# A change to a kernel

A Trainium2 kernel in Tile. Each change is traced through the code before it is run; then its result is given, and at the end why.

## The reference

~~~python
import jax, jax.numpy as jnp
from jax import lax
import numpy as np
D_MODEL = 1024
BATCH = 1
SEQ = 1024
DEPTH = 1
POOL_WIDTH = 512
POOL_WINDOWS = (2, 4, 8, 16)
N_POOL_GROUPS = len(POOL_WINDOWS)
POOL_GROUP = POOL_WIDTH // N_POOL_GROUPS
N_Q_HEADS = 8
N_KV_HEADS = 2
HEAD_DIM = 64
Q_GROUP = N_Q_HEADS // N_KV_HEADS
Q_WIDTH = N_Q_HEADS * HEAD_DIM
KV_WIDTH = N_KV_HEADS * HEAD_DIM
WINDOW = 128
BLOCK = 128
N_BRANCHES = 2
IN_WIDTH = POOL_WIDTH + Q_WIDTH + 2 * KV_WIDTH + N_BRANCHES * D_MODEL
D_FF = ((8 * D_MODEL + 3 * 256 - 1) // (3 * 256)) * 256
EPS = 1e-6
kernel_name = "hybrid_pool_swa_gated_encoder"
def rms_norm(x, gain):
    xf = x.astype(jnp.float32)
    y = xf * lax.rsqrt(jnp.mean(xf * xf, axis=-1, keepdims=True) + EPS)
    return (y * gain.astype(jnp.float32)).astype(x.dtype)
def alibi_slopes():
    h = jnp.arange(1, N_Q_HEADS + 1, dtype=jnp.float32)
    return jnp.exp2(-8.0 * h / N_Q_HEADS)
def multiscale_pool(z, w_group, scale):
    B, S, _ = z.shape
    zf = z.astype(jnp.float32)
    cs = jnp.pad(jnp.cumsum(zf, axis=1), ((0, 0), (1, 0), (0, 0)))
    t = jnp.arange(S)
    outs = []
    for g, w in enumerate(POOL_WINDOWS):
        sl = slice(g * POOL_GROUP, (g + 1) * POOL_GROUP)
        lo = jnp.clip(t - w // 2, 0, S)
        hi = jnp.clip(t + w // 2, 0, S)
        csg = cs[..., sl]
        count = (hi - lo).astype(jnp.float32)[None, :, None]
        mean = (csg[:, hi] - csg[:, lo]) / count
        outs.append(mean - zf[..., sl])
    d = jnp.stack(outs, axis=2).astype(z.dtype)
    y = jnp.einsum("bsgc,gcd->bsgd", d, w_group).reshape(B, S, POOL_WIDTH)
    return y * scale
def band_blocks(t, nb):
    B = t.shape[0]
    t = jnp.pad(t, ((0, 0), (BLOCK, BLOCK), (0, 0), (0, 0)))
    t = t.reshape(B, nb + 2, BLOCK, N_KV_HEADS, HEAD_DIM)
    return jnp.concatenate([t[:, :-2], t[:, 1:-1], t[:, 2:]], axis=2)
def windowed_gqa(q, k, v, sink):
    B, S, _ = q.shape
    nb = S // BLOCK
    qb = (q * (HEAD_DIM ** -0.5)).reshape(B, nb, BLOCK, N_KV_HEADS, Q_GROUP, HEAD_DIM)
    kb = band_blocks(k.reshape(B, S, N_KV_HEADS, HEAD_DIM), nb)
    vb = band_blocks(v.reshape(B, S, N_KV_HEADS, HEAD_DIM), nb)
    scores = jnp.einsum("bnqhgd,bnkhd->bnhgqk", qb, kb).astype(jnp.float32)
    a = jnp.arange(BLOCK)[:, None]
    c = jnp.arange(3 * BLOCK)[None, :]
    absdist = jnp.abs(a - c + BLOCK)
    kpos = (jnp.arange(nb)[:, None] - 1) * BLOCK + jnp.arange(3 * BLOCK)[None, :]
    kvalid = (kpos >= 0) & (kpos < S)
    mask = (absdist <= WINDOW)[None, :, :] & kvalid[:, None, :]
    slopes = alibi_slopes().reshape(N_KV_HEADS, Q_GROUP)[:, :, None, None]
    scores = scores - slopes * absdist.astype(jnp.float32)
    scores = jnp.where(mask[None, :, None, None, :, :], scores, -jnp.inf)
    sink_l = sink.astype(jnp.float32).reshape(N_KV_HEADS, Q_GROUP)[:, :, None, None]
    m = jnp.maximum(jnp.max(scores, axis=-1, keepdims=True), sink_l)
    p = jnp.exp(scores - m)
    denom = jnp.sum(p, axis=-1, keepdims=True) + jnp.exp(sink_l - m)
    p = (p / denom).astype(v.dtype)
    out = jnp.einsum("bnhgqk,bnkhd->bnqhgd", p, vb)
    return out.reshape(B, S, Q_WIDTH)
def setup_inputs(seed: int = 0) -> dict:
    key = jax.random.key(seed)
    ks = jax.random.split(key, 16)
    f32 = jnp.float32
    def dense(k, shape, fan_in):
        return jax.random.normal(k, shape, f32) * (fan_in ** -0.5)
    def gain(k, shape):
        return 1.0 + 0.05 * jax.random.normal(k, shape, f32)
    return {
        "x": jax.random.normal(ks[0], (BATCH, SEQ, D_MODEL), f32),
        "norm_mix": gain(ks[1], (DEPTH, D_MODEL)),
        "w_in": dense(ks[2], (DEPTH, D_MODEL, IN_WIDTH), D_MODEL),
        "w_pool_group": dense(ks[3], (DEPTH, N_POOL_GROUPS, POOL_GROUP, POOL_GROUP), POOL_GROUP),
        "pool_scale": gain(ks[4], (DEPTH, POOL_WIDTH)),
        "sink": 0.5 * jax.random.normal(ks[5], (DEPTH, N_Q_HEADS), f32),
        "w_pool_branch": dense(ks[6], (DEPTH, POOL_WIDTH, D_MODEL), POOL_WIDTH),
        "w_attn_branch": dense(ks[7], (DEPTH, Q_WIDTH, D_MODEL), Q_WIDTH),
        "w_out": dense(ks[8], (DEPTH, D_MODEL, D_MODEL), D_MODEL),
        "norm_ffn": gain(ks[9], (DEPTH, D_MODEL)),
        "w_ffn_gate": dense(ks[10], (DEPTH, D_MODEL, D_FF), D_MODEL),
        "w_ffn_up": dense(ks[11], (DEPTH, D_MODEL, D_FF), D_MODEL),
        "w_ffn_down": dense(ks[12], (DEPTH, D_FF, D_MODEL), D_FF),
        "norm_final": gain(ks[13], (D_MODEL,)),
    }
def reference(x, norm_mix, w_in, w_pool_group, pool_scale, sink, w_pool_branch,
              w_attn_branch, w_out, norm_ffn, w_ffn_gate, w_ffn_up, w_ffn_down, norm_final):
    splits = [POOL_WIDTH,
              POOL_WIDTH + Q_WIDTH,
              POOL_WIDTH + Q_WIDTH + KV_WIDTH,
              POOL_WIDTH + Q_WIDTH + 2 * KV_WIDTH,
              POOL_WIDTH + Q_WIDTH + 2 * KV_WIDTH + D_MODEL]
    h = x
    for l in range(DEPTH):
        u = rms_norm(h, norm_mix[l])
        proj = u @ w_in[l]
        z_pool, q, k, v, g_pool, g_attn = jnp.split(proj, splits, axis=-1)
        y_pool = multiscale_pool(z_pool, w_pool_group[l], pool_scale[l]) @ w_pool_branch[l]
        y_attn = windowed_gqa(q, k, v, sink[l]) @ w_attn_branch[l]
        merged = jax.nn.sigmoid(g_pool) * y_pool + jax.nn.sigmoid(g_attn) * y_attn
        h = h + merged @ w_out[l]
        u = rms_norm(h, norm_ffn[l])
        h = h + (jax.nn.silu(u @ w_ffn_gate[l]) * (u @ w_ffn_up[l])) @ w_ffn_down[l]
    return rms_norm(h, norm_final)
_drawn_inputs = setup_inputs
def setup_inputs(seed=0):
    import zlib
    import numpy as np
    out = dict(_drawn_inputs(seed))
    spreads = {}
    factors = {'sink': 8.0}
    for name, (base, spread) in spreads.items():
        noise = np.random.default_rng([zlib.crc32(name.encode()), seed]).standard_normal(out[name].shape)
        drawn = base * np.exp(spread * noise) if base else spread * noise
        out[name] = __import__('jax').numpy.asarray(drawn.astype(out[name].dtype))
    for name, factor in factors.items():
        out[name] = (out[name] * factor).astype(out[name].dtype)
    return out
~~~

## The kernel

This version passes the check below. Parts that the changes do not touch are left out, as marked.

~~~python
from contextlib import ExitStack
import concourse.bass as bass
import concourse.tile as tile
from concourse import mybir
from concourse.masks import make_identity
from concourse._compat import with_exitstack
F32 = mybir.dt.float32
F32R = mybir.dt.float32r
I32 = mybir.dt.int32
AF = mybir.ActivationFunctionType
ALU = mybir.AluOpType
P = 128
S = 1024
D = 1024
KT = D // P
NT = S // P
HALF = 512
POOL_WINDOWS = (2, 4, 8, 16)
NH = 8
HD = 64
FF = 2816
NF = FF // P
EPS = 1e-6
NEG = -3.0e38
C_Q = 512
C_K = 1024
C_V = 1152
C_G = 1280
# ... lines 29 to 35 stand in the diff
    nc = tc.nc
    x, out = x[0], out[0]
    w_in, w_out = w_in[0], w_out[0]
    w_pb, w_ab = w_pool_branch[0], w_attn_branch[0]
    w_g, w_u, w_d = w_ffn_gate[0], w_ffn_up[0], w_ffn_down[0]
    const = ctx.enter_context(tc.tile_pool(name="const", bufs=1))
    wpool = ctx.enter_context(tc.tile_pool(name="wpool", bufs=1))
    psum = ctx.enter_context(tc.tile_pool(name="psum", bufs=8, space=bass.MemoryType.PSUM))
    dram = ctx.enter_context(tc.tile_pool(name="dram", bufs=1, space=bass.MemoryType.DRAM))
    h_dram = dram.tile([S, D], F32, name="h_dram")
    g_dram = dram.tile([2 * D, S], F32, name="g_dram")
    act_dram = dram.tile([SPILL * P, S], F32, name="act_dram")
    q_dram = dram.tile([2 * P, S], F32, name="q_dram")
    a_dram = dram.tile([512, S], F32, name="a_dram")
    p_dram = dram.tile([512, S], F32, name="p_dram")
# ... lines 51 to 54 left out
    def split(src, hi, lo, scale=None, eng=None):
        if scale is None:
            ins = nc.scalar.copy(out=hi, in_=src)
            (eng or nc.vector).tensor_tensor(out=lo, in0=src, in1=as32(hi), op=ALU.subtract)
        else:
            ins = nc.scalar.activation(out=hi, in_=src, func=AF.Copy, scale=scale)
            nc.vector.scalar_tensor_tensor(out=lo, in0=src, scalar=scale, in1=as32(hi),
                                           op0=ALU.mult, op1=ALU.subtract)
# ... lines 63 to 71 left out
    def split_chunk(src, eng=None):
        hi = wpool.tile([P, 512], F32R, tag="whi", bufs=4, name="whi")
        lo = wpool.tile([P, 512], F32R, tag="wlo", bufs=4, name="wlo")
        if len(src.shape) == 3:
            split(src, hi.rearrange("p (k c) -> p k c", c=P), lo.rearrange("p (k c) -> p k c", c=P), eng=eng)
        else:
            split(src, hi, lo, eng=eng)
        return hi, lo
    def ahead(n):
        for _ in range(n):
            if len(ready) < len(specs):
                ready.append(specs[len(ready)]())
    def weights():
        i = state["used"]
        if i == len(ready):
            ahead(1)
        state["used"] = i + 1
        got, ready[i] = ready[i], None
        return got
    ORDER = ("P1", "P2", "P5", "P6", "P7", "P3", "P4")
    A_OF = {"P1": "A11", "P2": "A12", "P3": "S4", "P4": "A22", "P5": "S1", "P6": "S2", "P7": "S3"}
    BANK = {"P1": "Z", "P2": "Z", "P5": "X", "P3": "X", "P7": "Y", "P4": "Y", "P6": "W"}
    blocks = {}
    def block_weights(w, c0, unit, prod, kind, eng):
        if (prod == "P2" and kind != "whole") or (prod == "P1" and kind == "early"):
            return split_chunk(load_cols(w, 0 if prod == "P1" else 4, c0, P), eng)
        if prod == ("P5" if kind == "early" else "P1"):
            both = [load_cols(w, 4 * i, c0) for i in range(2)]
            blocks[unit] = [[both[i][:, :, s * P:(s + 1) * P] for s in range(2)] for i in range(2)]
# ... lines 101 to 104 left out
        if prod == "P1":
            return split_chunk(b11)
        if prod == "P2":
            return split_chunk(b21)
        if prod == "P5":
            return split_chunk(less(b11, b12, b11))
        if prod == "P6":
            return split_chunk(less(b11, b22, b11))
        if prod == "P7":
            return split_chunk(less(b12, b22, b12))
        if prod == "P3":
            return split_chunk(b22)
        return split_chunk(less(b21, b21, b11))
    def queue_products(sequence, columns, kinds, eng_of=lambda unit: None):
        for unit, prod in sequence:
            specs.append(lambda unit=unit, prod=prod: block_weights(
                *columns(unit), unit, prod, kinds.get(unit, "whole"), eng_of(unit)))
    psb, sb = {}, {}
    def product(unit, prod, combos, tile_of, dest, result, cols=slice(0, HALF), w=None):
        wh, wl = w or weights()
        key = (unit, BANK[prod])
        opening = prod not in ("P2", "P3", "P4")
        if opening and key not in psb:
            psb[key] = bank(BANK[prod])
        ps = psb[key][:, cols]
        hi, lo = combos[A_OF[prod]]
        for k in range(4):
            c = slice(k * P, (k + 1) * P)
            for i, (wt, at) in enumerate(((wh, hi), (wh, lo), (wl, hi))):
                nc.tensor.matmul(ps, wt[:, c], at[:, k, cols], start=opening and k == 0 and i == 0,
                                 stop=k == 3 and i == 2, skip_group_check=not opening)
        add = dict(op=ALU.add)
# ... lines 137 to 140 left out
        elif prod == "P2":
            if cols.stop == HALF:
                result(unit, 0, 0, psb[key])
        elif prod == "P5":
            sb[unit, "s5"] = tile_of("s5", unit)
            nc.scalar.copy(out=sb[unit, "s5"], in_=ps)
        elif prod == "P6":
            nc.vector.tensor_tensor(out=sb[unit, "s1"], in0=ps, in1=sb[unit, "s1"], **add)
        elif prod == "P7":
            t = tile_of("t3", unit)
            nc.vector.tensor_tensor(out=t, in0=ps, in1=sb[unit, "s1"], **add)
            out = dest(unit, 1, 1) or t
            nc.gpsimd.tensor_tensor(out=out, in0=t, in1=sb[unit, "s5"], **add)
            result(unit, 1, 1, out)
        elif prod == "P3":
            out = dest(unit, 0, 1) or sb[unit, "s5"]
            nc.vector.tensor_tensor(out=out, in0=ps, in1=sb[unit, "s1"], **add)
            result(unit, 0, 1, out)
        else:
            out = dest(unit, 1, 0) or sb[unit, "s1"]
            nc.vector.tensor_tensor(out=out, in0=ps, in1=sb[unit, "s1"], **add)
            result(unit, 1, 0, out)
    def mm3(ps, wh, wl, xh, xl, first, last):
        nc.tensor.matmul(ps, wh, xh, start=first, stop=False)
        nc.tensor.matmul(ps, wh, xl, start=False, stop=False)
        nc.tensor.matmul(ps, wl, xh, start=False, stop=last)
    warm = const.tile([P, 1], F32, name="warm")
# ... lines 168 to 171 left out
    gain = const.tile([P, D], F32, name="gain_mix", tag="gain", bufs=1)
# ... lines 173 to 190 left out
    def half_of(half):
        return slice(half * HALF, (half + 1) * HALF)
# ... lines 193 to 206 left out
    big = tc.alloc_tile_pool(name="big", bufs=2, side="right")
    u_rest = tc.alloc_tile_pool(name="u_rest", bufs=1, side="right")
    combos = {}
    a1 = [big.tile([P, 8, HALF], F32R, tag="big", name="a1") for _ in range(2)]
    for i, name in enumerate(("A11", "A12")):
        combos[name] = tuple(t[:, 4 * i:4 * i + 4] for t in a1)
    for name in ("S1", "S2", "S3", "S4", "A22"):
        combos[name] = tuple(u_rest.tile([P, 4, HALF], F32R, name="%s_%s" % (name, p)) for p in ("hi", "lo"))
    st = tc.alloc_tile_pool(name="st", bufs=1, side="right")
    later = []
    def in_tile(tag, unit):
        pool = const if tag == "c11" else st if tag == "s1" else later[0]
        return pool.tile([P, HALF], F32, tag=tag, bufs={"s1": 4, "c11": 1}.get(tag, 2), name=tag)
    zt, qq, kkh, kkl = {}, {}, {}, {}
    vv = {}
    def in_dest(unit, row, col):
        if unit in ("z01", "z23"):
            g = 2 * (unit == "z23") + col
            return zt[g][:, PAD + row * HALF:PAD + (row + 1) * HALF]
        return None
    def in_result(unit, row, col, src):
        sl = half_of(row)
        if unit[0] == "g":
            j = 2 * unit[1] + col
            out = in_tile("c11", unit) if (row, col) == (0, 0) else src
            nc.scalar.activation(out=out, in_=src, func=AF.Sigmoid)
            nc.sync.dma_start(out=g_dram[j * P:(j + 1) * P, sl], in_=out)
        elif unit in ("z01", "z23"):
            if (row, col) == (0, 0):
                nc.scalar.copy(out=in_dest(unit, 0, 0), in_=src)
        elif unit == "q23":
            out = src
            if (row, col) == (0, 0):
                out = in_tile("c11", unit)
                nc.scalar.copy(out=out, in_=src)
            nc.gpsimd.dma_start(out=q_dram[col * P:(col + 1) * P, sl], in_=out)
        elif unit == "q01":
            use_q(col, sl, src)
        elif col == 0:
            use_k(sl, src)
        else:
            use_v(row, src)
    def use_k(sl, src):
        for g in range(2):
            own = slice(g * HD, (g + 1) * HD)
            other = slice((1 - g) * HD, (2 - g) * HD)
            nc.scalar.copy(out=kkh[g][own, sl], in_=src[own])
            nc.scalar.copy(out=kkh[g][other, sl], in_=src[own])
            for o in (own, other):
                nc.vector.tensor_tensor(out=kkl[g][o, sl], in0=src[own], in1=as32(kkh[g][own, sl]), op=ALU.subtract)
    def use_v(row, src):
        ps = bank("vtp")
        for i in range(4):
            nc.tensor.transpose(out=ps[:, i * P:(i + 1) * P], in_=src[:, i * P:(i + 1) * P], identity=ident)
# ... lines 261 to 263 left out
    def use_q(j, sl, src):
        for i in range(2):
            own = slice(i * HD, (i + 1) * HD)
            other = slice((1 - i) * HD, (2 - i) * HD)
            q = qq[2 * j + i]
            nc.scalar.activation(out=q[own, sl], in_=src[own], func=AF.Copy, scale=HD ** -0.5)
            nc.vector.scalar_tensor_tensor(out=q[other, sl], in0=src[own], scalar=HD ** -0.5,
                                           in1=as32(q[own, sl]), op0=ALU.mult, op1=ALU.subtract)
    def in_product(unit, prod, **kw):
        product(unit, prod, combos, in_tile, in_dest, in_result, **kw)
    xin = tc.alloc_tile_pool(name="xin", bufs=1)
    xts = []
    def load_x(t):
        xt = xin.tile([P, D], F32, tag="xt", bufs=3, name="xt")
        for cs in ((half_of(0), half_of(1)) if t == 0 else (slice(0, D),)):
            nc.sync.dma_start(out=xt[:, cs], in_=x[t * P:(t + 1) * P, cs])
        if t == 0:
            nc.sync.dma_start(out=gain, in_=norm_mix[0:1, :].partition_broadcast(P))
        xts.append(xt)
    u_first = []
    def block_columns(t, u):
        ts = slice((t % 4) * P, (t % 4 + 1) * P)
        def to(name, src):
            ps = bank("tp")
            for k in range(4):
                nc.tensor.transpose(out=ps[:, k * P:(k + 1) * P], in_=src[:, k * P:(k + 1) * P], identity=ident)
            hi, lo = combos[name]
            split(ps.rearrange("p (k c) -> p k c", c=P), hi[:, :, ts], lo[:, :, ts])
        if t < 4:
            to("A11", u[:, half_of(0)])
            to("A12", u[:, half_of(1)])
            u_first.append(u)
            return
        u1, u2 = u[:, half_of(0)], u[:, half_of(1)]
        f1, f2 = u_first[t - 4][:, half_of(0)], u_first[t - 4][:, half_of(1)]
# ... lines 299 to 301 left out
        s = xin.tile([P, HALF], F32, tag="s", bufs=2, name="s")
        to("S1", combine(s, u1, u2, ALU.add))
# ... lines 304 to 311 left out
    for t in range(NT):
        xt = xts[t]
        junk = xin.tile([P, D], F32, tag="junk", bufs=1, name="junk")
        ssq = xin.tile([P, 1], F32, tag="ssq", bufs=2, name="ssq")
        if t == 0:
            sq2 = xin.tile([P, 2], F32, name="sq2")
            for i in range(2):
                nc.scalar.activation(out=junk[:, half_of(i)], in_=xt[:, half_of(i)], func=AF.Square,
                                     accum_out=sq2[:, i:i + 1])
            nc.vector.tensor_tensor(out=ssq, in0=sq2[:, 0:1], in1=sq2[:, 1:2], op=ALU.add)
# ... lines 322 to 324 left out
        ut = xin.tile([P, D], F32, tag="ut", bufs=6, name="ut")
        for cs in ((half_of(0), half_of(1)) if t == 0 else (slice(0, D),)):
            nc.vector.scalar_tensor_tensor(out=ut[:, cs], in0=xt[:, cs], scalar=rstd, in1=gain[:, cs],
                                           op0=ALU.mult, op1=ALU.mult)
# ... lines 329 to 331 left out
        if t == 0:
            ahead(2)
            load_x(2)
            ahead(2)
            load_x(3)
        if t == 1:
            w_first = [weights() for _ in range(4)]
        if t in (1, 3):
            for i in range(4):
                in_product(*sequence[i], cols=slice((t - 1) * P, (t + 1) * P), w=w_first[i])
            if t == 3:
                ahead(3)
        if t >= 4:
            in_product(*sequence[t])
# ... lines 346 to 351 stand in the diff
    nc.vector.tensor_scalar(out=nsink, in0=sink_b, scalar1=-1.0, scalar2=None, op0=ALU.mult)
    wg_raw = zp.tile([P, 4, P], F32, name="wg_raw")
    nc.sync.dma_start(out=wg_raw, in_=w_pool_group[0].rearrange("g c d -> c g d"))
    wg_hi = zp.tile([P, 4, P], F32R, name="wg_hi")
    wg_lo = zp.tile([P, 4, P], F32R, name="wg_lo")
    split(wg_raw, wg_hi, wg_lo)
    edge_n = zp.tile([P, 4, 2, PAD], F32, name="edge_n")
    edge_i = zp.tile([P, 4, 2, PAD], I32, name="edge_i")
    nc.gpsimd.memset(edge_i, 1)
    for g, w in enumerate(POOL_WINDOWS):
        nc.gpsimd.iota(edge_i[:, g, 0, :w // 2], pattern=[[1, w // 2]], base=w // 2, channel_multiplier=0)
        if w > 2:
            nc.gpsimd.iota(edge_i[:, g, 1, :w // 2 - 1], pattern=[[-1, w // 2 - 1]], base=w - 1,
                           channel_multiplier=0)
    nc.vector.tensor_copy(out=edge_n, in_=edge_i)
    nc.vector.reciprocal(out=edge_n, in_=edge_n)
    def z_tile(g):
        zt[g] = z = zp.tile([P, S + 2 * PAD], F32, tag="z", bufs=3, name="z")
        nc.gpsimd.memset(z[:, :PAD], 0.0)
        nc.gpsimd.memset(z[:, PAD + S:], 0.0)
    def windows(g):
        win, z = POOL_WINDOWS[g], zt[g]
        cur, span, length = z, 1, S + 2 * PAD
# ... lines 375 to 383 stand in the diff
        for e, t0, n in ends:
            nc.vector.tensor_tensor(out=edge[:, e, :n], in0=cur[:, lo + t0:lo + t0 + n],
# ... lines 386 to 391 stand in the diff
        for e, t0, n in ends:
# ... lines 393 to 400 stand in the diff
            p = zp.tile([P, HALF], F32, tag="p", bufs=2, name="p")
# ... lines 402 to 414 stand in the diff
            for g in range(2):
                kkh[g] = att.tile([P, S], F32R, tag="kkh", bufs=2, name="kkh")
                kkl[g] = att.tile([P, S], F32R, tag="kkl", bufs=2, name="kkl")
            for h in range(4):
# ... lines 419 to 427 stand in the diff
            u_rest.release()
    def queue_maps(w):
        for j in range(0, KT, 2):
            box = {}
# ... lines 432 to 465 stand in the diff
        nc.sync.dma_start(out=raw, in_=q_dram[h * P:(h + 1) * P, :])
        for i in range(2):
            qq[4 + 2 * h + i] = (att2 if h == 0 else att).tile([P, S], F32R, tag="qq", bufs=2 if h == 0 else 4,
                                                             name="qq")
# ... lines 470 to 485 stand in the diff
        return bias
    def scores(g, n, bias):
        j0, j1 = max(0, n - 1), min(NT - 1, n + 1)
# ... lines 489 to 496 stand in the diff
            nc.tensor.matmul(ps[:, :W], q, kkh[g][:, keys], start=True, stop=False)
            nc.tensor.matmul(ps[:, :W], q, kkl[g][:, keys], start=False, stop=True)
# ... lines 499 to 509 stand in the diff
        nc.scalar.activation(out=se, in_=se, func=AF.Exp)
# ... lines 511 to 521 stand in the diff
        pt = []
        for jj in range(nj):
            ps = bank("pt")
            for i in range(4):
                nc.tensor.transpose(out=ps[:, i * P:(i + 1) * P], in_=s[:, i, jj * P:(jj + 1) * P],
                                    identity=ident)
            hi = sm.tile([P, 512], F32R, tag="pth", bufs=3, name="pth")
            lo = sm.tile([P, 512], F32R, tag="ptl", bufs=3, name="ptl")
            split(ps, hi, lo)
            pt.append((hi, lo))
        return pt
    def values(unit, pt):
        g, n, j0, nj, s = unit
        ps = bank("pv")
        for jj in range(nj):
# ... lines 537 to 601 stand in the diff
        raw = raw_tile()
        nc.sync.dma_start(out=raw, in_=w_out[k * P:(k + 1) * P, :])
        split(raw, *wo[k])
    gain2 = const.tile([P, D], F32, tag="gain", bufs=1, name="gain_ffn")
    nc.scalar.dma_start(out=gain2, in_=norm_ffn[0:1, :].partition_broadcast(P))
    def split_merged(t, parts=1):
        mh = wo_a.tile([P, KT, P], F32R, tag="mh", bufs=2, name="mh")
        ml = wo_a.tile([P, KT, P], F32R, tag="ml", bufs=2, name="ml")
        for i in range(parts):
# ... lines 611 to 629 stand in the diff
        xt = op.tile([P, D], F32, tag="xt", bufs=2, name="xt2")
        nc.sync.dma_start(out=xt, in_=x[t * P:(t + 1) * P, :])
        return xt
    def finish(u2, t):
        ts = slice((t % 4) * P, (t % 4 + 1) * P)
        def emit(b, pv):
            nc.scalar.copy(out=merged[t // 4][:, 4 * b:4 * b + 4, ts], in_=pv)
            if t < 4:
                hi, lo = combos["A1%d" % (b + 1)]
                split(pv, hi[:, :, ts], lo[:, :, ts])
        transposed(u2, emit)
    xt = load_x2(0)
    for k in range(WO_A, KT):
        prep_wo(k)
    pend = None
    for t in range(NT):
# ... lines 646 to 649 left out
        ps = [bank("wo0"), bank("wo1")]
        for k in range(KT):
            wh, wl = wo[k]
            for i, (mt, wt) in enumerate(((mh, wh), (mh, wl), (ml, wh))):
                for n in range(2):
                    nc.tensor.matmul(ps[n], mt[:, k], wt[:, half_of(n)],
                                     start=k == 0 and i == 0, stop=k == KT - 1 and i == 2)
        for n in range(2):
            nc.vector.tensor_tensor(out=hx[:, half_of(n)], in0=ps[n], in1=hx[:, half_of(n)], op=ALU.add)
        nc.gpsimd.dma_start(out=h_dram[t * P:(t + 1) * P, :], in_=hx)
        u2 = op.tile([P, D], F32, tag="u2", bufs=2, name="u2")
# ... lines 661 to 663 left out
        nc.vector.scalar_tensor_tensor(out=u2, in0=hx, scalar=rstd, in1=gain2, op0=ALU.mult, op1=ALU.mult)
        if pend is not None:
# ... lines 666 to 669 left out
    f_kinds = {("f",) + u: "early" for u in FU[:2 * EARLY]}
# ... lines 671 to 675 left out
    ahead(3)
    def u_block(name):
        for k in range(4):
            hi, lo = (t[:, k] for t in combos[name])
            a11, a12, a21, a22 = (merged[r][:, 4 * i + k] for r in range(2) for i in range(2))
            s = a22
            if name == "S1":
                nc.vector.tensor_tensor(out=s, in0=a21, in1=s, op=ALU.add)
# ... lines 684 to 690 left out
            split(s, hi, lo)
    DN_ORDER = ("P1", "P5", "P2", "P7", "P6", "P4", "P3")
# ... lines 693 to 695 left out
    def load_down(i, c, k, prod):
# ... lines 697 to 699 left out
        nc.sync.dma_start(out=raws[i, c, prod, k][:, :n],
                          in_=w_d[f * P:(f + n) * P, half_of(c)].rearrange("(f p) c -> p f c", p=P))
# ... lines 702 to 705 left out
    def down_operands(prod, k):
        (a11, a21), (a12, a22) = [[acts[ROWS[i][k]][:, half_of(r)] for r in range(2)] for i in range(2)]
# ... lines 708 to 710 left out
        elif prod == "P5":
            a = dn_pool[0].tile([P, HALF], F32, tag="s1", bufs=2, name="dn_s1")
            nc.vector.tensor_tensor(out=a, in0=a21, in1=a22, op=ALU.add)
# ... lines 714 to 717 left out
        elif prod == "P7":
# ... lines 719 to 722 left out
        elif prod == "P6":
            a, b = a21, a11
            nc.vector.tensor_tensor(out=a, in0=a22, in1=a, op=sub)
            nc.gpsimd.tensor_tensor(out=b, in0=b, in1=down_weights(0, 0, k, prod), op=ALU.add)
        elif prod == "P4":
# ... lines 728 to 732 left out
        if prod == "P1" and k < 2:
            return split_chunk(b) + split_chunk(a)
        ah = dn_pool[0].tile([P, HALF], F32R, tag="ah", bufs=4, name="ah")
        al = dn_pool[0].tile([P, HALF], F32R, tag="al", bufs=4, name="al")
        ins = split(a, ah, al)
        if prod == "P5" and 2 <= k < 2 + NT:
            with tc.issue_after(ins):
                nc.scalar.dma_start(out=o[k - 2], in_=h_dram[(k - 2) * P:(k - 1) * P, :])
        return split_chunk(b) + (ah, al)
    for prod in DN_ORDER:
        for k in range(NK):
            down.append(lambda prod=prod, k=k: down_operands(prod, k))
    kept = {}
    sig = {}
    early_tiles = {tag: early.tile([P, HALF], F32, name=tag) for tag in ("s1g", "s1u")}
    late_pools = []
    def ff_tile(tag, unit):
        if tag == "c11":
            return in_tile(tag, unit)
        tag += "gu"[unit[1]]
        if not late_pools:
            return early_tiles[tag]
        return late_pools[1].tile([P, HALF], F32, tag=tag, bufs=1 if tag[-1] == "u" else 2, name=tag)
    def open_late():
# ... lines 757 to 763 stand in the diff
    def ff_result(unit, row, col, src):
        m_, j = unit[1:]
        f = 2 * j + col
        if m_ == 0:
            out = ff_tile("c11", unit) if (row, col) == (0, 0) else src
            nc.scalar.activation(out=out, in_=src, func=AF.Silu)
            sig[j, row, col] = out
            return
        g = sig.pop((j, row, col))
        if f >= SPILL:
            i = (f - SPILL) // 4
            if i not in kept:
                kept[i] = big.tile([P, 4, S], F32, tag="big", name="act")
            nc.vector.tensor_tensor(out=kept[i][:, (f - SPILL) % 4, half_of(row)], in0=src, in1=g, op=ALU.mult)
        else:
            nc.vector.tensor_tensor(out=g, in0=src, in1=g, op=ALU.mult)
            nc.gpsimd.dma_start(out=act_dram[f * P:(f + 1) * P, half_of(row)], in_=g)
    made = set(("A11", "A12"))
    for unit, prod in f_seq:
# ... lines 783 to 788 left out
        if name not in made:
            u_block(name)
            made.add(name)
        product(unit, prod, combos, ff_tile, lambda *_: None, ff_result)
        ahead(1)
        if len(ready) == len(specs) and not raws:
            acts.update({SPILL + f: kept[f // 4][:, f % 4] for f in range(NF - SPILL)})
            for k in range(0, 8, 2):
                load_down(0, 0, k, "P1")
# ... lines 798 to 806 stand in the diff
        nc.sync.dma_start(out=t, in_=act_dram[f * P:(f + 2) * P, :].rearrange("(f p) q -> p f q", p=P))
        acts[f], acts[f + 1] = t[:, 0], t[:, 1]
        if f == 10:
            load_down(0, 0, 8, "P1")
            load_down(0, 0, 10, "P1")
    gain3 = const.tile([P, D], F32, tag="gain", bufs=1, name="gain_fin")
    nc.scalar.dma_start(out=gain3, in_=norm_final.rearrange("(o d) -> o d", o=1).partition_broadcast(P))
    dn = tc.alloc_tile_pool(name="dn", bufs=1)
    dn_pool.append(dn)
    specs += down[1:]
    ahead(2)
    o += [dn.tile([P, D], F32, tag="o", bufs=NT, name="o") for _ in range(NT)]
    ssq = dn.tile([P, 2, NT], F32, name="ssq3")
    def add_to(t, c, src, eng=None):
        (eng or nc.vector).tensor_tensor(out=o[t][:, half_of(c)], in0=src, in1=o[t][:, half_of(c)], op=ALU.add)
    def square(t, c):
        junk = dn.tile([P, HALF], F32, tag="junk", bufs=1, name="junk3")
        nc.scalar.activation(out=junk, in_=o[t][:, half_of(c)], func=AF.Square, accum_out=ssq[:, c, t:t + 1])
    def last_norm(t):
        tot = dn.tile([P, 1], F32, tag="tot", bufs=2, name="tot")
        nc.vector.tensor_tensor(out=tot, in0=ssq[:, 0, t:t + 1], in1=ssq[:, 1, t:t + 1], op=ALU.add)
        rstd = rstd_of(tot, dn)
        nc.scalar.activation(out=o[t][:, :HALF], in_=o[t][:, :HALF], func=AF.Copy, scale=rstd)
        nc.sync.dma_start(out=out[t * P:(t + 1) * P, :HALF], in_=o[t][:, :HALF])
        cs = half_of(1)
        nc.vector.scalar_tensor_tensor(out=o[t][:, cs], in0=o[t][:, cs], scalar=rstd, in1=gain3[:, cs],
                                       op0=ALU.mult, op1=ALU.mult)
        nc.gpsimd.dma_start(out=out[t * P:(t + 1) * P, cs], in_=o[t][:, cs])
    def use_gain(t):
        nc.gpsimd.tensor_tensor(out=o[t][:, :HALF], in0=o[t][:, :HALF], in1=gain3[:, :HALF], op=ALU.mult)
    s1 = [dn.tile([P, HALF], F32, name="p1_%d" % t) for t in range(4)]
    groups = {}
    def done(prod, t, ps):
        if prod == "P1":
            nc.scalar.copy(out=s1[t], in_=ps)
        elif prod == "P5":
# ... lines 843 to 848 left out
        elif prod == "P7":
            add_to(4 + t, 1, ps)
        elif prod == "P6":
            nc.vector.tensor_tensor(out=s1[t], in0=ps, in1=s1[t], op=ALU.add)
# ... lines 853 to 856 left out
        elif prod == "P4":
# ... lines 858 to 865 left out
    for prod in DN_ORDER:
        if prod == "P2":
            ps = groups["P1"]
        elif prod == "P4":
            ps = groups["P7"]
# ... lines 871 to 873 left out
        opening = prod not in ("P2", "P4")
        def accumulate(k, t, got):
            wh, wl, ah, al = got
            ts = slice(t * P, (t + 1) * P)
            for e, (at, wt) in enumerate(((ah, wh), (ah, wl), (al, wh))):
# ... lines 879 to 881 left out
        for k in range(NK - late):
            got = weights()
            for t in range(4):
                accumulate(k, t, got)
            ahead(1)
        tail = [weights() for _ in range(late)]
# ... lines 888 to 892 left out
        ahead(1)
# ... lines 894 to 896 left out
    dn.release()
    spilled.release()
    big.release()
_INS = ["x", "norm_mix", "w_in", "w_pool_group", "pool_scale", "sink", "w_pool_branch", "w_attn_branch", "w_out",
        "norm_ffn", "w_ffn_gate", "w_ffn_up", "w_ffn_down", "norm_final"]
_OUTS = [((1, S, D), "float32")]
def kernel(**inputs):
    import numpy as _np
    import concourse.bacc as _bacc
    import concourse.tile as _tile
    from concourse import mybir as _mybir
    from concourse.bass_utils import run_bass_kernel_spmd as _run
    nc = _bacc.Bacc("TRN2", target_bir_lowering=False, num_devices=1)
    arrays, args = {}, []
    for name in _INS:
        a = _np.ascontiguousarray(inputs[name])
        arrays[f"in_{name}_dram"] = a
        args.append(nc.dram_tensor(f"in_{name}_dram", a.shape, _mybir.dt.from_np(a.dtype), kind="ExternalInput").ap())
# ... lines 915 to 921 stand in the diff
    return got[0]
~~~

## The check

Each version is built for the chip and then run in the instruction-level simulator with its race detector on. The run must end, and the outputs must be finite and agree with the reference within bounds. A version can fail by a data race, a semaphore race, a deadlock, NaN or inf, wrong values, a read of memory that it has not written, or a refusal by the build. The simulator fills memory that was never written with NaN and refuses most reads of bytes that still belong to an earlier tile. Tile gives a tile its slot at its first write; tiles of one tag take their slots in the order in which the code first writes them, while other ready work may be reordered; a deadlock over slots is found when the kernel is built.

## Change 1, to the kernel above

~~~diff
--- before.py
+++ after.py
@@ -29,7 +29,11 @@
 PAD = 8
 SPILL = 14
 TAIL = 4
-POOL_STEPS = 13
+STEPS = (0, 0, 1, 1, 1, 1, 1, 1, 1, 1, 2, 2, 1, 1, 2, 2, 2, 2, 2)
+LAG = 3
+P_AT = 1
+BIAS_AT = 5
+POOL_HEADS = (2, 3)
 @with_exitstack
 def encoder_kernel(ctx, tc, x, norm_mix, w_in, w_pool_group, pool_scale, sink, w_pool_branch,
                    w_attn_branch, w_out, norm_ffn, w_ffn_gate, w_ffn_up, w_ffn_down, norm_final, out):
@@ -346,6 +350,14 @@
             ahead(1)
     xin.release()
     later.append(tc.alloc_tile_pool(name="st2", bufs=1, side="right"))
+    both = const.tile([P, D], F32, tag="gain", bufs=1, name="dist")
+    dist, far = both[:, :3 * P], both[:, 3 * P:6 * P]
+    dist_i = far.bitcast(I32)
+    nc.gpsimd.iota(dist_i, pattern=[[-1, 3 * P]], base=P, channel_multiplier=1)
+    nc.vector.tensor_copy(out=dist, in_=dist_i)
+    nc.vector.tensor_scalar(out=far, in0=dist, scalar1=-1.0, scalar2=None, op0=ALU.mult)
+    nc.vector.tensor_tensor(out=dist, in0=dist, in1=far, op=ALU.max)
+    nc.vector.tensor_scalar(out=far, in0=dist, scalar1=float(P), scalar2=NEG, op0=ALU.is_gt, op1=ALU.mult)
     zp = tc.alloc_tile_pool(name="zp", bufs=1)
     nc.sync.dma_start(out=sink_b, in_=sink[0:1, :].partition_broadcast(P))
     nc.sync.dma_start(out=psc, in_=pool_scale.rearrange("o (g p) -> p (o g)", p=P))
@@ -375,9 +387,10 @@
         while span < win:
             length -= span
             nxt = zp.tile([P, S + 2 * PAD], F32, tag="zs", bufs=2, name="zs")
-            nc.gpsimd.tensor_tensor(out=nxt[:, :length], in0=cur[:, :length], in1=cur[:, span:span + length],
+            nc.vector.tensor_tensor(out=nxt[:, :length], in0=cur[:, :length], in1=cur[:, span:span + length],
                                     op=ALU.add)
             cur, span = nxt, 2 * span
+            yield
         lo = PAD - win // 2
         ends = [(0, 0, win // 2)] + ([(1, S - win // 2 + 1, win // 2 - 1)] if win > 2 else [])
         edge = zp.tile([P, 2, PAD], F32, tag="edge", bufs=2, name="edge")
@@ -386,6 +399,7 @@
                                     in1=edge_n[:, g, e, :n], op=ALU.mult)
             nc.vector.tensor_tensor(out=edge[:, e, :n], in0=edge[:, e, :n],
                                     in1=z[:, PAD + t0:PAD + t0 + n], op=ALU.subtract)
+        yield
         d = cur[:, lo:lo + S]
         nc.vector.scalar_tensor_tensor(out=d, in0=d, scalar=1.0 / win, in1=z[:, PAD:PAD + S],
                                        op0=ALU.mult, op1=ALU.subtract)
@@ -393,8 +407,10 @@
             nc.vector.tensor_copy(out=d[:, t0:t0 + n], in_=edge[:, e, :n])
         d_hi = zp.tile([P, S], F32R, tag="d_hi", bufs=1, name="d_hi")
         d_lo = zp.tile([P, S], F32R, tag="d_lo", bufs=1, name="d_lo")
+        yield
         split(d, d_hi, d_lo)
         for half in range(2):
+            yield
             sl = half_of(half)
             ps = bank("gm")
             mm3(ps, wg_hi[:, g], wg_lo[:, g], d_hi[:, sl], d_lo[:, sl], True, True)
@@ -402,13 +418,19 @@
             nc.scalar.activation(out=p, in_=ps, func=AF.Copy, scale=psc[:, g:g + 1])
             nc.gpsimd.dma_start(out=p_dram[g * P:(g + 1) * P, sl], in_=p)
     att = None
+    jobs = []
     for i, (unit, prod) in enumerate(sequence):
         if i < NT:
             continue
         if prod == "P1" and unit in ("z01", "z23"):
             z_tile(2 * (unit == "z23"))
             z_tile(2 * (unit == "z23") + 1)
+        if jobs and next(jobs[0], "end") == "end":
+            jobs.pop(0)
         if prod == "P1" and unit == "kv":
+            for job in jobs:
+                for _ in job:
+                    pass
             zp.release()
             att = tc.alloc_tile_pool(name="att", bufs=1)
             vv[0] = att.tile([P, NT, 2, 2, HD], F32R, name="vv")
@@ -419,9 +441,9 @@
                 qq[h] = att.tile([P, S], F32R, tag="qq", bufs=4, name="qq")
         in_product(unit, prod)
         ahead(1)
-        for g, after in enumerate((("z01", "P4"), ("z23", "P5"), ("z23", "P4"), (("g", 4), "P7"))):
+        for g, after in enumerate((("z01", "P4"), ("z01", "P4"), ("z23", "P4"), ("z23", "P4"))):
             if (unit, prod) == after:
-                windows(g)
+                jobs.append(windows(g))
         if (unit, prod) == sequence[-len(deferred) - 1]:
             later[0].release()
             st.release()
@@ -432,34 +454,33 @@
             def chunk(j, s, box=box):
                 if s == 0:
                     box["r"] = load_cols(w, 0, j * P)
-                return split_chunk(box["r"][:, :, s * P:(s + 1) * P], nc.gpsimd if w is w_pb else None)
+                return split_chunk(box["r"][:, :, s * P:(s + 1) * P], nc.gpsimd)
             for s in range(2):
                 specs.append(lambda j=j, s=s, chunk=chunk: chunk(j, s))
     queue_maps(w_pb)
-    queue_maps(w_ab)
+    for _ in range(2):
+        queue_maps(w_ab)
     pp = tc.alloc_tile_pool(name="pp", bufs=1, side="right")
     merged = []
     def halves(pool, names):
         return [pool.tile([P, 4, S], F32R, name=n) for n in names]
-    def load_branch(src, hi, lo):
-        for h in range(2):
+    def load_branch(src, hi, lo, halves_=(0, 1)):
+        for h in halves_:
             for t in (0, 2):
                 raw = raw_tile().rearrange("p (t q) -> p t q", t=2)
                 nc.sync.dma_start(out=raw, in_=src[t * P:(t + 2) * P, half_of(h)].rearrange("(t p) q -> p t q", p=P))
                 split(raw, hi[:, t:t + 2, half_of(h)], lo[:, t:t + 2, half_of(h)])
-    def load_gate(pool, j):
-        gt = pool.tile([P, S], F32, tag="sg", bufs=2, name="sg")
-        nc.sync.dma_start(out=gt, in_=g_dram[j * P:(j + 1) * P, :])
+    def load_gate(pool, j, half):
+        gt = pool.tile([P, HALF], F32, tag="sg", bufs=4, name="sg")
+        nc.sync.dma_start(out=gt, in_=g_dram[j * P:(j + 1) * P, half_of(half)])
         return gt
-    def branch(j, half, w, hi, lo, gt):
-        sl = half_of(half)
+    def branch(w, hi, lo, sl):
         ps = bank("br")
         for k in range(4):
             c = slice(k * P, (k + 1) * P)
             mm3(ps, w[0][:, c], w[1][:, c], hi[:, k, sl], lo[:, k, sl], k == 0, k == 3)
         return ps
     p_hi, p_lo = halves(pp, ("p_hi", "p_lo"))
-    load_branch(p_dram, p_hi, p_lo)
     att2 = tc.alloc_tile_pool(name="att2", bufs=1)
     def load_q(h):
         raw = raw_tile()
@@ -470,16 +491,8 @@
         for half in range(2):
             use_q(2 + h, half_of(half), raw[:, half_of(half)])
     sm = tc.alloc_tile_pool(name="sm", bufs=1)
-    dist_i = sm.tile([P, 3 * P], I32, name="dist_i")
-    nc.gpsimd.iota(dist_i, pattern=[[-1, 3 * P]], base=P, channel_multiplier=1)
-    dist = sm.tile([P, 3 * P], F32, name="dist")
-    nc.vector.tensor_copy(out=dist, in_=dist_i)
-    far = sm.tile([P, 3 * P], F32, name="far")
-    nc.vector.tensor_scalar(out=far, in0=dist, scalar1=-1.0, scalar2=None, op0=ALU.mult)
-    nc.vector.tensor_tensor(out=dist, in0=dist, in1=far, op=ALU.max)
-    nc.vector.tensor_scalar(out=far, in0=dist, scalar1=float(P), scalar2=NEG, op0=ALU.is_gt, op1=ALU.mult)
     def bias_of(g):
-        bias = sm.tile([P, 4, 3 * P], F32, tag="bias", bufs=1, name="bias")
+        bias = sm.tile([P, 4, 3 * P], F32, tag="bias", bufs=2, name="bias")
         for i in range(4):
             nc.vector.scalar_tensor_tensor(out=bias[:, i], in0=dist, scalar=-(2.0 ** -(4 * g + i + 1)), in1=far,
                                            op0=ALU.mult, op1=ALU.add)
@@ -489,8 +502,8 @@
         nj = j1 - j0 + 1
         W, c0 = nj * P, (j0 - n + 1) * P
         keys = slice(j0 * P, j0 * P + W)
-        s = sm.tile([P, 4, 3 * P], F32, tag="s", bufs=2, name="s")
-        mx = sm.tile([P, 4], F32, tag="mx", bufs=2, name="mx")
+        s = sm.tile([P, 4, 3 * P], F32, tag="s", bufs=3, name="s")
+        mx = sm.tile([P, 4], F32, tag="mx", bufs=3, name="mx")
         for i in range(4):
             ps = bank("sc")
             q = qq[4 * g + i][:, n * P:(n + 1) * P]
@@ -499,11 +512,11 @@
             nc.vector.tensor_tensor_reduce(out=s[:, i, :W], in0=ps[:, :W], in1=bias[:, i, c0:c0 + W], scale=1.0,
                                            scalar=NEG, op0=ALU.add, op1=ALU.max, accum_out=mx[:, i:i + 1])
         hs = slice(4 * g, 4 * g + 4)
-        negm = sm.tile([P, 4], F32, tag="negm", bufs=2, name="negm")
+        negm = sm.tile([P, 4], F32, tag="negm", bufs=3, name="negm")
         nc.vector.scalar_tensor_tensor(out=negm, in0=mx, scalar=-1.0, in1=nsink[:, hs], op0=ALU.mult, op1=ALU.min)
-        se = sm.tile([P, 4], F32, tag="se", bufs=2, name="se")
+        se = sm.tile([P, 4], F32, tag="se", bufs=3, name="se")
         nc.vector.tensor_tensor(out=se, in0=negm, in1=sink_b[:, hs], op=ALU.add)
-        den = sm.tile([P, 4], F32, tag="den", bufs=2, name="den")
+        den = sm.tile([P, 4], F32, tag="den", bufs=3, name="den")
         for i in range(4):
             nc.scalar.activation(out=s[:, i, :W], in_=s[:, i, :W], func=AF.Exp, bias=negm[:, i:i + 1],
                                  accum_out=den[:, i:i + 1])
@@ -511,11 +524,8 @@
         nc.vector.tensor_tensor(out=den, in0=den, in1=se, op=ALU.add)
         nc.vector.reciprocal(out=den, in_=den)
         for i in range(4):
-            if i == 1:
-                nc.scalar.activation(out=s[:, i, :W], in_=s[:, i, :W], func=AF.Copy, scale=den[:, i:i + 1])
-            else:
-                (nc.gpsimd if i > 1 else nc.vector).tensor_scalar(
-                    out=s[:, i, :W], in0=s[:, i, :W], scalar1=den[:, i:i + 1], scalar2=None, op0=ALU.mult)
+            (nc.gpsimd if i in POOL_HEADS else nc.vector).tensor_scalar(
+                out=s[:, i, :W], in0=s[:, i, :W], scalar1=den[:, i:i + 1], scalar2=None, op0=ALU.mult)
         return g, n, j0, nj, s
     def probs(unit):
         g, n, j0, nj, s = unit
@@ -537,65 +547,74 @@
             v = vv[0][:, j0 + jj, g].rearrange("p a d -> p (a d)")
             nc.tensor.matmul(ps, v, pt[jj][0], start=jj == 0, stop=False)
             nc.tensor.matmul(ps, v, pt[jj][1], start=False, stop=jj == nj - 1)
-        low = sm.tile([HD, 512], F32, tag="low", bufs=1, name="low")
+        low = in_tile("c11", None)[:HD]
         nc.scalar.copy(out=low, in_=ps[HD:])
         at = sm.tile([P, 2, P], F32, tag="at", bufs=2, name="at")
         a = ps[:HD].rearrange("p (t b q) -> p t b q", t=2, b=2)
         b = low.rearrange("p (t b q) -> p t b q", t=2, b=2)
         for o in range(2):
             nc.vector.tensor_tensor(out=at[o * HD:(o + 1) * HD], in0=a[:, :, o], in1=b[:, :, o], op=ALU.add)
-        nc.gpsimd.dma_start(
+        nc.sync.dma_start(
             out=a_dram[2 * g * P:(2 * g + 2) * P, n * P:(n + 1) * P].rearrange("(t p) q -> p t q", p=P), in_=at)
     units = [(g, n) for g in range(2) for n in range(NT)]
-    pool_steps = [(j, half) for j in range(KT) for half in range(2)]
-    pb, pg = {}, {}
-    def pool_step():
-        if not pool_steps:
-            return
-        j, half = pool_steps.pop(0)
-        if half == 0:
-            pb[j], pg[j] = weights(), load_gate(pp, j)
-        if not merged:
-            merged.extend(big.tile([P, KT, HALF], F32, tag="big", name="merged") for _ in range(2))
-        ps = branch(j, half, pb[j], p_hi, p_lo, pg[j])
-        nc.vector.tensor_tensor(out=merged[half][:, j], in0=ps, in1=pg[j][:, half_of(half)], op=ALU.mult)
-        if half == 1:
+    pool_steps = [(0, j, half) for j in range(KT) for half in range(2)]
+    pool_steps += [(1, j, half) for half in range(2) for j in range(KT)]
+    held, brs = {}, []
+    def branch_step():
+        b, j, half = pool_steps.pop(0)
+        sl = half_of(half)
+        if b == 0:
+            if half == 0:
+                held["w"] = weights()
+            pool, hi, lo = pp, p_hi, p_lo
+            if not merged:
+                merged.extend(big.tile([P, KT, HALF], F32, tag="big", name="merged") for _ in range(2))
+        else:
+            if not brs:
+                pp.release()
+                brs.append(tc.alloc_tile_pool(name="br", bufs=1, side="right"))
+                brs.extend(halves(brs[0], ("a_hi", "a_lo")))
+            if j == 0:
+                load_branch(a_dram, *brs[1:], (half,))
+            held["w"] = weights()
+            pool, hi, lo = brs
+        gt = load_gate(pool, b * KT + j, half)
+        ps = branch(held["w"], hi, lo, sl)
+        if b == 0:
+            nc.vector.tensor_tensor(out=merged[half][:, j], in0=ps, in1=gt, op=ALU.mult)
+        else:
+            nc.vector.tensor_tensor(out=gt, in0=ps, in1=gt, op=ALU.mult)
+            nc.gpsimd.tensor_tensor(out=merged[half][:, j], in0=merged[half][:, j], in1=gt, op=ALU.add)
+        if b == 1 or half == 1:
             ahead(1)
-    scored, valued, bias = [], [], None
-    for i in range(len(units) + 2):
-        if valued:
+    scored, valued, biases = [], [], []
+    for i in range(len(units) + LAG):
+        if i == P_AT:
+            load_branch(p_dram, p_hi, p_lo)
+        if len(scored) >= LAG or (scored and i >= len(units)):
+            u = scored.pop(0)
+            valued.append((u, probs(u)))
+        if len(valued) > 1 or (valued and i >= len(units)):
             values(*valued.pop(0))
+        for _ in range(STEPS[i]):
+            branch_step()
         if i < len(units):
             g, n = units[i]
-            if n == 0:
-                bias = bias_of(g)
-                if g == 0:
-                    load_q(0)
-                else:
-                    load_q(1)
-            scored.append(scores(g, n, bias))
-        if (i + 1) * POOL_STEPS // len(units) > i * POOL_STEPS // len(units) or i >= len(units):
-            pool_step()
-        if len(scored) > 1 or i >= len(units):
-            if scored:
-                u = scored.pop(0)
-                valued.append((u, probs(u)))
+            if i in (0, BIAS_AT):
+                biases.append(bias_of(len(biases)))
+            if i in (4, 8):
+                load_q(i // 4 - 1)
+            scored.append(scores(g, n, biases[g]))
     while valued:
         values(*valued.pop(0))
     sm.release()
     att2.release()
     att.release()
-    br = tc.alloc_tile_pool(name="br", bufs=1)
-    a_hi, a_lo = halves(br, ("a_hi", "a_lo"))
-    load_branch(a_dram, a_hi, a_lo)
-    while pool_steps:
-        pool_step()
-    pp.release()
-    first = tc.alloc_tile_pool(name="first", bufs=1, side="right")
+    first = tc.alloc_tile_pool(name="first", bufs=1)
     combos = {}
     for name in ("A11", "A12"):
         combos[name] = tuple(first.tile([P, 4, HALF], F32R, name="%s_%s" % (name, s)) for s in ("hi", "lo"))
-    wo_a = tc.alloc_tile_pool(name="wo_a", bufs=1, side="right")
+    wo_a = tc.alloc_tile_pool(name="wo_a", bufs=1)
     WO_A = 2
     wo = [tuple(wo_a.tile([P, D], F32R, name="wo%d_%s" % (k, s)) for s in ("hi", "lo")) for k in range(WO_A)]
     def prep_wo(k):
@@ -611,19 +630,13 @@
             ks = slice(i * KT // parts, (i + 1) * KT // parts)
             split(merged[t // 4][:, ks, (t % 4) * P:(t % 4 + 1) * P], mh[:, ks], ml[:, ks])
         return mh, ml
-    for j in range(KT):
-        wa, gt = weights(), load_gate(br, KT + j)
-        for half in range(2):
-            sl = half_of(half)
-            ps = branch(j, half, wa, a_hi, a_lo, gt)
-            nc.vector.tensor_tensor(out=gt[:, sl], in0=ps, in1=gt[:, sl], op=ALU.mult)
-            nc.gpsimd.tensor_tensor(out=merged[half][:, j], in0=merged[half][:, j], in1=gt[:, sl], op=ALU.add)
-        ahead(1)
-        if j >= KT - WO_A:
-            prep_wo(j - KT + WO_A)
+    while pool_steps:
+        if len(pool_steps) in (4, 2):
+            prep_wo(2 - len(pool_steps) // 2)
+        branch_step()
     m = split_merged(0, 2)
-    br.release()
-    early = tc.alloc_tile_pool(name="early", bufs=1)
+    brs[0].release()
+    early = tc.alloc_tile_pool(name="early", bufs=1, side="right")
     op = tc.alloc_tile_pool(name="op", bufs=1)
     wo += [tuple(op.tile([P, D], F32R, name="wo%d_%s" % (k, s)) for s in ("hi", "lo")) for k in range(WO_A, KT)]
     def load_x2(t):
@@ -757,7 +770,7 @@
         finish(*pend)
         op.release()
         wo_a.release()
-        second = tc.alloc_tile_pool(name="second", bufs=1, side="right")
+        second = tc.alloc_tile_pool(name="second", bufs=1)
         for name in ("S1", "S2", "S3", "S4", "A22"):
             combos[name] = tuple(second.tile([P, 4, HALF], F32R, name="%s_%s" % (name, s)) for s in ("hi", "lo"))
         late_pools.extend((second, tc.alloc_tile_pool(name="ff", bufs=1)))
@@ -798,9 +811,9 @@
         if (unit, prod) == f_seq[-1]:
             specs.append(down[0])
     late_pools[1].release()
-    early.release()
     late_pools[0].release()
     first.release()
+    early.release()
     spilled = tc.alloc_tile_pool(name="spilled", bufs=1, side="right")
     for f in [12, 10] + list(range(0, 10, 2)):
         t = spilled.tile([P, 2, S], F32, name="act%d" % f)
@@ -915,7 +928,7 @@
     for i, (shape, dtype) in enumerate(_OUTS):
         dt = _mybir.dt.from_np(_np.dtype(dtype))
         args.append(nc.dram_tensor(f"out_{i}_dram", shape, dt, kind="ExternalOutput").ap())
-    with _tile.TileContext(nc) as tc:
+    with _tile.TileContext(nc, schedule_with_timeline_sim=True) as tc:
         encoder_kernel(tc, *args)
     r = _run(nc, [arrays], core_ids=[0])
     got = tuple(r.results[0][f"out_{i}_dram"] for i in range(len(_OUTS)))
~~~

### Trace

1. Hunks in order.
   - Constants: `STEPS`, `LAG`, `P_AT`, `BIAS_AT`, `POOL_HEADS`.
   - `dist`/`far` move into a const tile of tag "gain".
   - `windows` becomes a generator, with its doubling adds on VectorE and four jobs started at new points.
   - `queue_maps(w_ab)` runs twice and its subtracts go to GpSimd.
   - `load_branch` takes a list of halves; `load_gate` gives a half tile, tag "sg", 4 bufs.
   - `sm` changes: bias 2 bufs; s, mx, negm, se, den 3; `low` moves to c11.
   - The `at` store goes to the sync queue.
   - One loop interleaves scores, probs, values and both branches.
   - `pp` is released early and `br` goes to the right. `first`, `wo_a` and `second` go left, `early` right, and the releases are reordered.
   - `TileContext` gets `schedule_with_timeline_sim=True`.

2. `both` has tag "gain", bufs=1. Its first write (the iota) comes after the last reader of `gain` in the t loop, and its last readers are in `bias_of`, at i=0 and i=5. `gain2` is written after those. Columns 0:384 and 384:768 fit in 1024. `dist_i = far.bitcast(I32)` is copied to `dist` before `far` is overwritten through the same tile, so tracked accesses order it. The values p - c + 128 are as before.

3. Generator trips for g=0 (win 2): the first next does one add, the second the edges, the third `d`, the fourth the split, the fifth and sixth one half each. Does each piece get emitted? `next(jobs[0], "end")` advances only the head job, and before `zp.release()` every remaining job is drained. A partly consumed generator continues correctly in `for _ in job`. The removed trigger `("g", 4), "P7"` preceded the release of `zp`, and the z jobs start at P4 of their units, when both rows and both columns are written.

4. Tag "z" has 3 slots and four tiles. `z_tile(3)` is emitted at z23 P1, perhaps while `windows(0)` is unfinished (the sequence order is left out). Can that close a cycle? The memset of z3 waits for z0's release. The last access of z0 is the third trip, `in1=z[:, PAD:PAD + S]`. It needs z01's products, a "zs" slot and `edge_n`, but no PSUM bank and nothing of z3. The trips up to that access are VectorE work, while the waiting memset is on GpSimd. Each window's zs chain alternates two slots whose readers come before the reuse. Window 1 starts its zs after the split of window 0. No cycle appears.

5. The doubling add on VectorE reads two SBUF views with the same start partition and writes another tile, so there is no overlap between input and output. Both are F32, which is legal.

6. The `STEPS` count is 19 entries = 16 + 3. The sum is 8 + 4 + 2 + 10 = 24. `pool_steps` has 16 + 16 = 32, so eight remain, `(1, j, 1)`. The final `while` calls `prep_wo(0)` at length 4 and `prep_wo(1)` at length 2, which are exactly the WO_A = 2 entries.

7. The weights: b=0 takes 8, at half 0, and runs `ahead(1)` at half 1. b=1 takes 16, each with `ahead(1)`. The specs are 8 from `w_pb` and 2 x 8 from `w_ab`, in j order per half. That agrees with `for half in range(2) for j in range(KT)`. The next specs belong to the FFN, so no unit gets a wrong weight. The GpSimd subtract reads the SBUF raw and hi tiles, with no PSUM operand.

8. Attention pipeline. At i=0,1,2 only scores are appended. At i=3 probs(0) runs; at i=4 probs(1), then values(0). In general iteration i emits values(i-4). At i=15, values(11) is emitted, then steps 17 and 18. Step 17 is `(1, 0, 0)`, which loads half 0 of `a_dram`: tokens 0..511, all 512 rows. Those rows need units g=0 n=0..3 and g=1 n=0..3, index 11 being the last. It is written just before, and the DRAM tile is tracked. Half 1 is loaded at the first remaining step, after `while valued` has emitted values(15). At i=16, 17, 18 the values are 12, 13, 14, so nothing is skipped.

9. Slots across probs and values: probs(new) now precedes values(old), with pth/ptl at 3 slots and nj up to 3. Does the split of the new unit wait for something that waits for it? The copy into pth needs the old unit's pv matmuls. Those need the old pth (already written) and one bank. The new transposes hold at most 3 of 8 banks. Earlier banks (sc, br, the previous pv) drain through `s`, `mx`, `merged`, `gt`, `low` and `at`, none of which needs new pth. The PE can reach the pv matmuls behind the transposes, so even in strict emission order this progresses.

10. Tag s, 3 slots: scores(3) at i=3 needs s of unit 0, whose transposes are emitted at i=3 before it. mx, negm, se and den have the same lag or shorter lives. The bias tiles: bias_of(1) at i=5 takes the second slot, and `biases[g]` is first read with g=1 at i=8.

11. `load_q(0)` at i=4 fills qq[4], qq[5] from att2. `load_q(1)` at i=8 takes two slots of att's qq, freed by qq[0] and qq[1]. The last readers are in scores(0,7) at i=7. scores(1,0) follows the load at i=8. `load_branch(p_dram)` at i=1 precedes the first branch step at i=2.

12. `low = in_tile("c11", None)[:HD]` is 64 x 512 on partitions 0..63, as the old tile was. The sum takes one PSUM operand and one SBUF operand. c11 has one slot; the earlier writers are finished in code order, and each `low` is read by the two adds before the next one.

13. Pool stacks.
    - Right: big, pp; pp released, br; br released, early; early released, spilled.
    - Left: att, att2, sm are released in reverse; then first, wo_a, op; op and wo_a released; second, ff; release ff, second, first; then dn.

    Every release is at the top of its side. `pp.release()` comes at step 17, after p_hi's last use in step 16.

14. Space: `br` has 32 KiB of halves plus 4 x 2 KiB gates, as `pp` had. `sm` grows by 6144 (bias) and 6144 (s), and loses 4608 (dist, far, dist_i) and 2048 (low): about +5.5 KiB. The raw tile count in `wpool` is left out, so the total cannot be formed. The later phases hold the same pools on other sides.

15. The `at` store on sync is a same-dtype F32 copy, which HWDGE allows. The Trainium skill demands a completion wait before a DMA reads what another wrote; `a_dram` is a tracked tile, so that wait is generated. `merged` is updated on GpSimd from SBUF only. Head 1's scaling on VectorE with a [P,1] `den` is legal.

16. Weighing: no fault is found. The riskiest new access is the early read of half 0 of `a_dram` at i=15, closed by `values(*valued.pop(0))` standing before the `branch_step()` loop with unit 11. Left as risks are the 5.5 KiB growth in a phase whose total is not visible, and the new scheduler option together with slot order. The forecast is a pass.

Verdict before the run: it passes the check (chance of passing: 79 in 100).

### Result

The version passed the check.

## Why change 1 passed

A near version produced NaN or inf:

~~~text
NonfiniteError: a_dram_70 has 32768 nan elements, 25%
~~~

From that version to this one:

~~~diff
--- before.py
+++ after.py
@@ -31,5 +31,5 @@
 TAIL = 4
 STEPS = (0, 0, 1, 1, 1, 1, 1, 1, 1, 1, 2, 2, 1, 1, 2, 2, 2, 2, 2)
-LAG = 2
+LAG = 3
 P_AT = 1
 BIAS_AT = 5
@@ -592,5 +592,5 @@
         if i == P_AT:
             load_branch(p_dram, p_hi, p_lo)
-        if len(scored) > LAG or (scored and i >= len(units)):
+        if len(scored) >= LAG or (scored and i >= len(units)):
             u = scored.pop(0)
             valued.append((u, probs(u)))
~~~

The code decides this. The pipeline most easily breaks in its drain. Each trip of `for i in range(len(units) + LAG)` starts probs for at most one unit. `while valued` afterwards empties `valued` but never looks at `scored`.

With `len(scored) >= LAG` and LAG 3, unit 0 leaves `scored` at i=3. Units 13, 14 and 15 remain before i=16, and the trips i=16, 17, 18 take them. `while valued` then emits values(15). All 16 units are stored before the last eight steps call `load_branch(a_dram, *brs[1:], (half,))` for half 1.

The near version tests `len(scored) > LAG` with LAG 2, so it also first pops at i=3, but its loop has only 18 trips. Trips 16 and 17 take units 13 and 14. Unit 15, that is g=1, n=7, stays in `scored` and its `nc.sync.dma_start` into `a_dram` is never issued. It would have filled 256 rows by 128 columns, 32768 elements. The load with t=2, h=1 reads 256 by 512 = 131072 elements, of which 32768 are 25%. Both numbers match the message. That the message comes from this load is likely, since it names only `a_dram_70`.

On a chip. No chip run of this version is shown, and a pass in the simulator leaves that open.

The trace in hindsight. The forecast was right. Step 8 decided it: it ran the drain through i=16, 17, 18 to values(15) and found "nothing is skipped". Step 16 ranks the half 0 load at i=15 as riskiest, while the near run broke in the tail that feeds half 1; step 8 had closed both. One detail is false: step 1 says four window jobs are "started at new points", but the diff moves only two triggers, g=1 from z23 P5 to z01 P4 and g=3 from ("g", 4) P7 to z23 P4. Those of g=0 and g=2 stay where they were, and nothing in the verdict rests on this. Step 3's claim that the removed trigger preceded `zp.release()` rests on the sequence, which is left out. Steps 4 and 14 also lacked printed lines for the order and the space total. The pass settles for the simulator the doubts about the 5632-byte net growth of bias, s, the moved tiles and `low`, about slot order, and about the new scheduler option.

To carry over. When a change deepens a software pipeline in a loop, count the units still queued after the last input trip against the drain trips, and check that the last unit's store is emitted before the load that reads it.
